# Two-layer trunk with gated convolution, differential attention, feed-forward and embedding gates

A Trainium2 kernel in Tile, and a series of changes to it. Each change is traced through the code, then its result is given.

The kernel keeps the activations as eight resident chunks `h[c]` of 128 channels by 512 tokens and streams one weight tile after another through `weight()`, which splits each into a high and a low part for the three matmuls of `mm3`. Matmuls accumulate in PSUM tiles of the tags `mm`, `sc` and `tp`, with 4, 2 and 2 slots, and the vector and scalar engines evacuate the results and, with GPSIMD, normalise and gate them. The first layer is a gated depthwise convolution with a layer norm, the second is causal differential attention cut into `stage_s`, `stage_t`, `stage_a` and `stage_o`, and each layer ends in `ffn` and `ple`. The first three attention stages are drawn from one list and interleaved with the projections that surround them. Tile derives the semaphores from the code order of reads and writes, and a tile whose tag has no free slot waits until an earlier tile of that tag has had its last reader.

## The inputs

The reference program's inputs, by name, type and shape:

~~~text
x: float32 [1, 512, 1024]
p: float32 [2, 1, 512, 256]
conv_norm_g: float32 [1, 1024]
conv_w_pw1: float32 [1, 1024, 2048]
conv_b_pw1: float32 [1, 2048]
conv_dw_w: float32 [1, 31, 1024]
conv_dw_b: float32 [1, 1024]
conv_ln_g: float32 [1, 1024]
conv_ln_b: float32 [1, 1024]
conv_w_pw2: float32 [1, 1024, 1024]
conv_b_pw2: float32 [1, 1024]
attn_norm_g: float32 [1, 1024]
attn_w_qkv: float32 [1, 1024, 3072]
attn_q_norm_g: float32 [1, 64]
attn_k_norm_g: float32 [1, 64]
attn_lambda_q1: float32 [1, 64]
attn_lambda_k1: float32 [1, 64]
attn_lambda_q2: float32 [1, 64]
attn_lambda_k2: float32 [1, 64]
attn_sub_norm_g: float32 [1, 128]
attn_w_o: float32 [1, 1024, 1024]
rel_bias: float32 [32, 8]
ffn_norm_g: float32 [2, 1024]
ffn_w_gate: float32 [2, 1024, 2816]
ffn_w_up: float32 [2, 1024, 2816]
ffn_w_down: float32 [2, 2816, 1024]
ple_norm_g: float32 [2, 1024]
ple_w_gate: float32 [2, 1024, 1024]
ple_w_proj: float32 [2, 256, 1024]
~~~

## The kernel

This version passes the check below.

~~~python
import math
from functools import partial
from contextlib import ExitStack
import numpy as np
import concourse.bass as bass
import concourse.tile as tile
from concourse import mybir
from concourse._compat import with_exitstack
from concourse.masks import make_identity
F32 = mybir.dt.float32
F32R = mybir.dt.float32r
AF = mybir.ActivationFunctionType
ALU = mybir.AluOpType
AX = mybir.AxisListType
PSUM = bass.MemoryType.PSUM
DRAM = bass.MemoryType.DRAM
P = 128
S = 512
D = 1024
NC = D // P
NH = 8
DH = 64
KW = 31
DFF = 2816
FC = DFF // P
PARTS = [(0, 8), (8, 8), (16, 6)]
EPS = 1e-6
LAMBDA_INIT = 0.8 - 0.6 * math.exp(-0.3 * 1)
NEG = -1.0e30
RW = 640
VEC = {}
_at = 0
for _n, _c in (
    ("conv_g", 8), ("b_pw1", 16), ("dw_b", 8), ("ln_g", 8), ("ln_b", 8), ("b_pw2", 8),
    ("attn_g", 8), ("ffn_g0", 8), ("ffn_g1", 8), ("ple_g0", 8), ("ple_g1", 8),
    ("sub_g", 1), ("q_g", 1), ("k_g", 1), ("dw_w", 8 * KW),
):
    VEC[_n] = (_at, _c)
    _at += _c
NV = _at
N_PW1, N_PROJ, N_PW2, N_PLE, N_V, N_QK, N_WO = 16, 2, 8, 8, 8, 16, 8
N_FFN = sum(2 * n + NC for _, n in PARTS)
PE_TAPS = (0, 5, 5, 6, 6, 7, 10, 18)
POOL_TAPS = (12, 11, 11, 11, 11, 11, 10, 5)
@with_exitstack
def trunk(ctx, tc, xT, pT, wts, vec, rel, onehot, lamv, out):
    nc = tc.nc
    V, A, G, T = nc.vector, nc.scalar, nc.gpsimd, nc.tensor
    pool = ctx.enter_context(tc.tile_pool(name="sb", bufs=1))
    psum = ctx.enter_context(tc.tile_pool(name="ps", bufs=1, space=PSUM))
    dram = ctx.enter_context(tc.tile_pool(name="dr", bufs=1, space=DRAM))
    uid = [0]
    def sb(shape, tag, bufs, dt=F32):
        uid[0] += 1
        return pool.tile(shape, dt, tag=tag, name=f"{tag}_{uid[0]}", bufs=bufs)
    def ps(tag, bufs, shape=(P, S)):
        uid[0] += 1
        return psum.tile(list(shape), F32, tag=tag, name=f"{tag}_{uid[0]}", bufs=bufs)
    mm = lambda: ps("mm", 4)
    sc = lambda: ps("sc", 2)
    tp = lambda: ps("tp", 2)
    wk = lambda dt=F32, shape=(P, S): sb(list(shape), "wk", 4, dt)
    big = lambda dt=F32, shape=(P, S): sb(list(shape), "big", 5, dt)
    f = lambda ap: ap.bitcast(F32)
    vt = sb([P, NV], "vec", 1)
    NVA = VEC["dw_w"][0]
    nc.scalar.dma_start(vt[:, :NVA], vec[:, :NVA])
    def col(name, i=0):
        a, _ = VEC[name]
        return vt[:, a + i : a + i + 1]
    ident = sb([P, P], "ident", 1)
    make_identity(nc, ident)
    ones = sb([P, P], "ones", 1)
    V.memset(ones, 1.0)
    mhalf = sb([P, 8], "mhalf", 1)
    V.memset(mhalf, -0.5)
    wnext = [0]
    def weight(n=1024, pieces=1, between=()):
        i = wnext[0]
        wnext[0] += 1
        raw = sb([P, 1024], "wraw", 2)
        hi = sb([P, 1024], "whi", 4, F32R)
        lo = sb([P, 1024], "wlo", 4, F32R)
        for k in range(pieces):
            cut = slice(k * n // pieces, (k + 1) * n // pieces)
            nc.sync.dma_start(raw[:, cut], wts[i, :, cut])
            if k < len(between):
                between[k]()
            A.copy(hi[:, cut], raw[:, cut])
            V.tensor_tensor(lo[:, cut], raw[:, cut], f(hi[:, cut]), ALU.subtract)
        return hi, lo
    def mm3(acc, a, b, first, last):
        (ah, al), (bh, bl) = a, b
        T.matmul(acc, al, bh, start=first, stop=False)
        T.matmul(acc, ah, bl, start=False, stop=False)
        T.matmul(acc, ah, bh, start=False, stop=last)
    def wpart(w, k):
        return tuple(t[:, k * P : (k + 1) * P] for t in w)
    def both(t):
        return t[0], t[1]
    h = [sb([P, S], f"h{c}", 1) for c in range(NC)]
    def split_scaled(src, scale, hi, lo):
        A.activation(hi, src, AF.Copy, scale=scale)
        V.scalar_tensor_tensor(lo, src, scale, f(hi), ALU.mult, ALU.subtract)
    class Norm:
        def __init__(self, g, acc_engine=None):
            self.g, self.u, self.acc = g, [], sb([P, S], "acc", 1)
            self.eng = acc_engine or G
        def chunk(self, c):
            hi = sb([P, S], f"A{2 * c}", 1, F32R)
            lo = sb([P, S], f"A{2 * c + 1}", 1, F32R)
            split_scaled(h[c], col(self.g, c), hi, lo)
            self.u.append((hi, lo))
            if c == 0:
                A.activation(self.acc, h[c], AF.Square)
            else:
                sq = wk()
                A.activation(sq, h[c], AF.Square)
                self.eng.tensor_tensor(self.acc, self.acc, sq, ALU.add)
        def columns(self):
            t = tp()
            for b in range(4):
                T.matmul(t[:, b : b + 1], self.acc[:, b * P : (b + 1) * P], ones[:, 0:1], start=True, stop=True)
            return rsqrt_cols(t[:, 0:4], 4, 1.0 / D)
        def rows(self):
            r = sb([P, S], "rb", 1)
            A.copy(r, to_rows(self.columns()))
            return r
    def rsqrt_cols(src, n, inv):
        v = sb([P, 8], "v8", 2)
        V.tensor_scalar(v[:, :n], src, inv, EPS, ALU.mult, ALU.add)
        r = sb([P, 8], "r8", 2)
        G.tensor_tensor(r[:, :n], v[:, :n], mhalf[:, :n], ALU.pow)
        return r[:, :n]
    def to_rows(r):
        dg = wk()
        V.tensor_tensor(
            dg.rearrange("p (b t) -> p b t", b=4),
            ident.unsqueeze(1).to_broadcast([P, 4, P]),
            r.unsqueeze(2).to_broadcast([P, 4, P]),
            ALU.mult,
        )
        t = tp()
        T.matmul(t, ones, dg, start=True, stop=True)
        return t
    norm = Norm("conv_g")
    def load(c):
        return lambda: nc.sync.dma_start(h[c], xT[c])
    w0 = weight(pieces=2, between=(load(0),))
    norm.chunk(0)
    w1 = weight(pieces=2, between=(load(1), load(2)))
    pairs = [(w1, w0)]
    for c in range(3, NC):
        load(c)()
    nc.sync.dma_start(vt[:, NVA:], vec[:, NVA:])
    for c in range(1, NC):
        norm.chunk(c)
    NPE = max(PE_TAPS)
    dwh = sb([P, NC, NPE], "dwh", 1, F32R)
    dwl = sb([P, NC, NPE], "dwl", 1, F32R)
    dww = vt[:, VEC["dw_w"][0] : VEC["dw_w"][0] + NC * KW].rearrange("p (c j) -> p c j", c=NC)[:, :, 0:NPE]
    A.copy(dwh, dww)
    V.tensor_tensor(dwl, dww, f(dwh), ALU.subtract)
    def pfeatures(layer):
        raw = sb([P, 1024], "wraw", 2)
        nc.sync.dma_start(raw, pT[layer])
        hi, lo = sb([P, 1024], "C1", 2, F32R), sb([P, 1024], "C2", 2, F32R)
        A.copy(hi, raw)
        V.tensor_tensor(lo, raw, f(hi), ALU.subtract)
        return hi, lo
    def project(ph, m, w, o, step=lambda: None):
        acc = mm()
        for k in range(2):
            mm3(
                acc,
                wpart(w, 2 * (m % 4) + k),
                tuple(t[:, k * S : (k + 1) * S] for t in ph),
                k == 0,
                k == 1,
            )
            step()
        A.copy(o, acc)
        return o
    y = []
    PAD = KW - 1
    ups = {}
    accs = {}
    dgs = [0]
    parts = {}
    rb = None
    tmean = None
    def half(w):
        acc = mm()
        for k in range(NC):
            mm3(acc, wpart(w, k), norm.u[k], k == 0, k == NC - 1)
        return acc
    def wt(c, j):
        return col("dw_w", c * KW + j)
    def pe_taps(c):
        acc = accs[c] = sc()
        if not PE_TAPS[c]:
            return
        uh, ul = parts[c]
        for j in range(PE_TAPS[c]):
            if j % 2 == 0:
                dg = sb([P, 4, P], f"D{dgs[0] % 8}", 1, F32R)
                dgs[0] += 1
            dh, dl = dg[:, j % 2 * 2], dg[:, j % 2 * 2 + 1]
            A.activation(dh, ident, AF.Copy, scale=f(dwh[:, c, j : j + 1]))
            A.activation(dl, ident, AF.Copy, scale=f(dwl[:, c, j : j + 1]))
            mm3(
                acc, (dh, dl), (uh[:, j : j + S], ul[:, j : j + S]),
                j == 0, j == PE_TAPS[c] - 1,
            )
    def other_taps(c):
        up, acc = ups[c], accs[c]
        tap = lambda j: up[:, j : j + S]
        a, b = PE_TAPS[c], PE_TAPS[c] + POOL_TAPS[c]
        pacc = wk()
        for j in range(a, b):
            if j == a:
                A.activation(pacc, tap(j), AF.Identity, scale=wt(c, j), bias=col("dw_b", c))
            else:
                pr = sb([P, S], f"C{2 + j % 2}", 2)
                A.activation(pr, tap(j), AF.Copy, scale=wt(c, j))
                G.tensor_tensor(pacc, pacc, pr, ALU.add)
        if not a:
            V.tensor_scalar(acc, tap(b), wt(c, b), None, ALU.mult)
            b += 1
        for j in range(b, KW):
            V.scalar_tensor_tensor(acc, tap(j), wt(c, j), acc, ALU.mult, ALU.add)
        yc = sb([P, S], f"B{c}", 1)
        V.tensor_tensor(yc, acc, pacc, ALU.add)
        y.append(yc)
    def mean(c):
        T.matmul(tmean, ones, y[c], start=(c == 0), stop=(c == NC - 1))
    for c in range(NC):
        wa, wg = pairs[c]
        if c == 0:
            pg, pa = half(wg), half(wa)
            rb = norm.rows()
            tmean = tp()
        if c + 1 < NC:
            pairs.append((weight(), weight())[::-1])
        if c > 0:
            pg = half(wg)
            pe_taps(c - 1)
            pa = half(wa)
        tg, ta = big(), big()
        V.tensor_tensor(tg, pg, rb, ALU.mult)
        A.activation(tg, tg, AF.Sigmoid, bias=col("b_pw1", 8 + c))
        V.tensor_tensor(ta, pa, rb, ALU.mult)
        up = ups[c] = sb([P, S + PAD], f"C{c % 2}", 2)
        G.memset(up[:, :PAD], 0.0)
        V.scalar_tensor_tensor(up[:, PAD:], ta, col("b_pw1", c), tg, ALU.add, ALU.mult)
        if PE_TAPS[c]:
            parts[c] = sb([P, S + PAD], "wth", 2, F32R), sb([P, S + PAD], "wtl", 2, F32R)
            A.copy(parts[c][0], up)
            V.tensor_tensor(parts[c][1], up, f(parts[c][0]), ALU.subtract)
        if c > 0:
            other_taps(c - 1)
        if c > 1:
            mean(c - 2)
    pe_taps(NC - 1)
    mean(NC - 2)
    other_taps(NC - 1)
    mean(NC - 1)
    tvar = sc()
    for c in range(NC):
        V.scalar_tensor_tensor(y[c], tmean, -1.0 / D, y[c], ALU.mult, ALU.add)
        sq = wk()
        A.activation(sq, y[c], AF.Square)
        T.matmul(tvar, ones, sq, start=(c == 0), stop=(c == NC - 1))
    vs = sb([P, 8], "v8", 2)
    junk = wk()
    for b in range(4):
        V.tensor_tensor_reduce(
            out=junk[:, b * P : (b + 1) * P], in0=tvar[:, b * P : (b + 1) * P], in1=ident,
            scale=1.0, scalar=0.0, op0=ALU.mult, op1=ALU.add, accum_out=vs[:, b : b + 1],
        )
    lrow = to_rows(rsqrt_cols(vs[:, 0:4], 4, 1.0 / D))
    pp = []
    ph = pfeatures(0)
    for m in range(NC):
        if m % 4 == 0:
            w = weight()
        pp.append(project(ph, m, w, sb([P, S], f"D{m}", 1)))
    z = []
    for c in range(NC):
        V.tensor_tensor(y[c], y[c], lrow, ALU.mult)
        A.activation(y[c], y[c], AF.Silu, scale=col("ln_g", c), bias=col("ln_b", c))
        hi = sb([P, S], f"A{2 * c}", 1, F32R)
        lo = sb([P, S], f"A{2 * c + 1}", 1, F32R)
        A.copy(hi, y[c])
        V.tensor_tensor(lo, y[c], f(hi), ALU.subtract)
        z.append((hi, lo))
    def linear(n_in, src, consume, group0=1, before=None, after=None):
        m = 0
        while m < NC:
            g = group0 if m == 0 else 1
            ws = [weight(n_in * P) for _ in range(g)]
            accs = [mm() for _ in range(g)]
            for k in range(n_in):
                if before:
                    before(k)
                for w_, a_ in zip(ws, accs):
                    mm3(a_, wpart(w_, k), src[k], k == 0, k == n_in - 1)
                    if after:
                        after()
            for i in range(g):
                consume(m + i, accs[i])
            m += g
    norm = Norm("ffn_g0")
    def add_conv(m, acc):
        V.scalar_tensor_tensor(h[m], acc, col("b_pw2", m), h[m], ALU.add, ALU.add)
        norm.chunk(m)
    linear(NC, z, add_conv, 3)
    def ffn(norm, after):
        rb = None
        for at, (f0, n) in enumerate(PARTS):
            hid = []
            for i in range(n):
                wg, wu = weight(), weight()
                pg, pu = mm(), mm()
                for k in range(NC):
                    mm3(pg, wpart(wg, k), norm.u[k], k == 0, k == NC - 1)
                for k in range(NC):
                    mm3(pu, wpart(wu, k), norm.u[k], k == 0, k == NC - 1)
                if rb is None:
                    rb = norm.rows()
                tg, tu = big(), big()
                V.tensor_tensor(tg, pg, rb, ALU.mult)
                A.activation(tg, tg, AF.Silu)
                V.tensor_tensor(tu, pu, rb, ALU.mult)
                V.tensor_tensor(tu, tu, tg, ALU.mult)
                hl = sb([P, 2, S], f"B{i}", 1, F32R)
                A.copy(hl[:, 0], tu)
                V.tensor_tensor(hl[:, 1], tu, f(hl[:, 0]), ALU.subtract)
                hid.append((hl[:, 0], hl[:, 1]))
            def add(m, acc):
                V.tensor_tensor(h[m], acc, h[m], ALU.add)
                if at == len(PARTS) - 1:
                    after.chunk(m)
            linear(n, hid, add, 2)
    def ple(norm, pp, after):
        rb = []
        def gate(m, acc):
            if not rb:
                rb.append(norm.rows())
            t = big()
            V.tensor_tensor(t, acc, rb[0], ALU.mult)
            A.activation(t, t, AF.Sigmoid)
            V.tensor_tensor(t, t, pp[m], ALU.mult)
            V.tensor_tensor(h[m], h[m], t, ALU.add)
            after(m)
        linear(NC, norm.u, gate)
    n2 = Norm("ple_g0")
    ffn(norm, n2)
    norm = Norm("attn_g")
    ple(n2, pp, norm.chunk)
    rl = sb([33, NH], "rl", 1)
    V.memset(rl, 1.0)
    nc.scalar.dma_start(rl[0:32, :], rel)
    oh = sb([33, RW], "C0", 2)
    nc.scalar.dma_start(oh, onehot)
    brow = sb([NH, RW], "C1", 2)
    for k in range(2):
        t = tp()
        T.matmul(t[0:NH, 0 : RW // 2], rl, oh[:, k * (RW // 2) : (k + 1) * (RW // 2)], start=True, stop=True)
        V.tensor_copy(brow[:, k * (RW // 2) : (k + 1) * (RW // 2)], t[0:NH, 0 : RW // 2])
    scr = dram.tile([NH, RW], F32, tag="scr", name="scr")
    nc.scalar.dma_start(scr, brow)
    def bias(hd):
        b = sb([P, S], "bias", 2)
        nc.scalar.dma_start(b, bass.AP(scr.tensor, scr.offset + hd * RW, [[1, P], [1, S]]))
        return b
    lv = wk(F32, (P, 4, DH))
    nc.scalar.dma_start(lv, bass.AP(lamv.tensor, lamv.offset, [[0, P], [DH, 4], [1, DH]]))
    V.tensor_tensor(lv[:, 0:2], lv[:, 0:2], lv[:, 2:4], ALU.mult)
    lam = sb([P, 4], "lam", 1)
    V.tensor_reduce(out=lam[:, 0:2], in_=lv[:, 0:2], op=ALU.add, axis=AX.X)
    A.activation(lam[:, 0:2], lam[:, 0:2], AF.Exp)
    V.tensor_tensor(lam[:, 2:3], lam[:, 1:2], lam[:, 0:1], ALU.subtract)
    V.tensor_scalar(lam[:, 3:4], lam[:, 2:3], -LAMBDA_INIT, None, ALU.add)
    mlam = lam[:, 3:4]
    gains = sb([P, 2], "gains", 1)
    V.tensor_scalar(gains[:, 0:1], col("q_g"), float(DH) ** -0.5, None, ALU.mult)
    V.tensor_scalar(gains[:, 1:2], col("sub_g"), 1.0 - LAMBDA_INIT, None, ALU.mult)
    u = norm.u
    rcol = [None]
    def slab():
        ws = [weight() for _ in range(4)]
        return [
            tuple(t[:, j * S : (j + 1) * S] for t in ws[k])
            for k in range(4)
            for j in range(2)
        ]
    def tokens(ws, tb, between=()):
        acc = mm()
        for k in range(NC):
            a = tuple(t[:, tb * P : (tb + 1) * P] for t in u[k])
            mm3(acc, a, ws[k], k == 0, k == NC - 1)
            if k < len(between):
                between[k]()
        if rcol[0] is None:
            r = sb([P, 4], "rcol", 1)
            V.tensor_copy(r, norm.columns())
            rcol[0] = r
        return acc, rcol[0][:, tb : tb + 1]
    val = {}
    for s in range(2):
        ws = slab()
        for tb in range(4):
            acc, r = tokens(ws, tb)
            vt_ = sb([P, 4, 2, P], f"B{4 * s + tb}", 1, F32R)
            a3 = acc.rearrange("p (h d) -> p h d", h=4)
            A.activation(vt_[:, :, 0, :], a3, AF.Copy, scale=r)
            V.scalar_tensor_tensor(vt_[:, :, 1, :], a3, r, f(vt_[:, :, 0, :]), ALU.mult, ALU.subtract)
            for i in range(4):
                val[4 * s + i, tb] = vt_[:, i].rearrange("p a d -> p (a d)")
    qk = {}
    def unit(pair, ws, tb, between):
        if tb == 0:
            qk[pair] = [sb([P, 2, S], f"C{i}", 2, F32R) for i in range(4)]
        acc, r = tokens(ws, tb, between)
        q = big()
        A.activation(q, acc, AF.Copy, scale=r)
        sq = wk()
        G.tensor_tensor(sq, q, q, ALU.mult)
        ss = sb([P, 8], "v8", 2)
        V.tensor_reduce(out=ss, in_=sq.rearrange("p (g d) -> p g d", g=8), op=ALU.add, axis=AX.X)
        rs = rsqrt_cols(ss, 8, 1.0 / DH)
        q3 = q.rearrange("p (g d) -> p g d", g=8)
        G.tensor_tensor(q3, q3, rs.unsqueeze(2).to_broadcast([P, 8, DH]), ALU.mult)
        return pair, tb, q
    def unit_end(pair, tb, q):
        qh, ql, kh, kl = qk[pair]
        t = tp()
        for i in range(4):
            T.transpose(t[:, i * P : (i + 1) * P], q[:, i * P : (i + 1) * P], ident)
        t4 = t.rearrange("p (h c t) -> p h c t", h=2, c=2)
        for c, g, hi, lo in ((0, gains[:, 0:1], qh, ql), (1, col("k_g"), kh, kl)):
            cut = slice(tb * P, (tb + 1) * P)
            A.activation(hi[:, :, cut], t4[:, :, c], AF.Copy, scale=g)
            V.scalar_tensor_tensor(lo[:, :, cut], t4[:, :, c], g, f(hi[:, :, cut]), ALU.mult, ALU.subtract)
    biases = {}
    state = {}
    def stage_s(hd, qb):
        if qb == 0:
            biases[hd] = bias(hd)
        b = biases[hd]
        n = (qb + 1) * P
        brev = bass.AP(b.tensor, b.offset + (S - 1) - (S - n), [list(b.ap[0]), [-1, n]])
        qh, ql, kh, kl = qk[hd // 2]
        i = hd % 2
        es, st = [], sb([P, 8], "st", 4)
        for c in range(2):
            rows = slice(c * DH, (c + 1) * DH)
            cut = slice(qb * P, (qb + 1) * P)
            acc = sc()
            mm3(
                acc[:, :n],
                (qh[rows, i, cut], ql[rows, i, cut]),
                (kh[rows, i, 0:n], kl[rows, i, 0:n]),
                True, True,
            )
            e = big()
            V.tensor_tensor_reduce(
                out=e[:, :n], in0=acc[:, :n], in1=brev, scale=-1.0, scalar=3.0e38,
                op0=ALU.add, op1=ALU.min, accum_out=st[:, c : c + 1],
            )
            A.activation(e[:, :n], e[:, :n], AF.Exp, scale=-1.0, bias=st[:, c : c + 1], accum_out=st[:, 2 + c : 3 + c])
            es.append(e)
        V.reciprocal(st[:, 4:6], st[:, 2:4])
        V.tensor_tensor(st[:, 6:7], st[:, 5:6], mlam, ALU.mult)
        V.tensor_scalar(es[1][:, :n], es[1][:, :n], st[:, 6:7], None, ALU.mult)
        V.scalar_tensor_tensor(es[0][:, :n], es[0][:, :n], st[:, 4:5], es[1][:, :n], ALU.mult, ALU.add)
        state[hd, qb] = es[0]
    def stage_t(hd, qb):
        w_ = state[hd, qb]
        n = (qb + 1) * P
        t = tp()
        for k in range(qb + 1):
            T.transpose(t[:, k * P : (k + 1) * P], w_[:, k * P : (k + 1) * P], ident)
        hi, lo = sb([P, S], "wth", 2, F32R), sb([P, S], "wtl", 2, F32R)
        A.copy(hi[:, :n], t[:, :n])
        V.tensor_tensor(lo[:, :n], t[:, :n], f(hi[:, :n]), ALU.subtract)
        state[hd, qb] = hi, lo
    oacc = {}
    osb = {}
    def stage_a(hd, qb):
        if qb % 2 == 0:
            oacc[hd, qb // 2] = mm()
        o = oacc[hd, qb // 2][:, (qb % 2) * 2 * P : (qb % 2 + 1) * 2 * P]
        hi, lo = state[hd, qb]
        for k in range(qb + 1):
            cut = slice(k * P, (k + 1) * P)
            T.matmul(o, hi[:, cut], val[hd, k], start=(k == 0), stop=False)
            T.matmul(o[:, 0:P], lo[:, cut], val[hd, k][:, 0:P], start=False, stop=(k == qb))
        if qb % 2 == 1:
            if qb == 1:
                osb[hd] = sb([P, S], f"D{hd}", 1)
            half = osb[hd][:, (qb // 2) * 2 * P : (qb // 2 + 1) * 2 * P].rearrange("p (a d) -> p a d", a=2)
            t4 = oacc[hd, qb // 2].rearrange("p (a c d) -> p a c d", a=2, c=2)
            A.copy(half, t4[:, :, 1])
            V.tensor_tensor(half, t4[:, :, 0], half, ALU.add)
        if qb == 3:
            o_ = osb[hd]
            sq = wk()
            A.activation(sq, o_, AF.Square)
            ss = sb([P, 8], "v8", 2)
            V.tensor_reduce(out=ss[:, 0:4], in_=sq.rearrange("p (g d) -> p g d", g=4), op=ALU.add, axis=AX.X)
            rs = rsqrt_cols(ss[:, 0:4], 4, 1.0 / P)
            o3 = o_.rearrange("p (g d) -> p g d", g=4)
            G.tensor_tensor(o3, o3, rs.unsqueeze(2).to_broadcast([P, 4, P]), ALU.mult)
    ot = {}
    def stage_o(hd):
        t = tp()
        for i in range(4):
            T.transpose(t[:, i * P : (i + 1) * P], osb[hd][:, i * P : (i + 1) * P], ident)
        hi = sb([P, S], f"A{2 * hd}", 1, F32R)
        lo = sb([P, S], f"A{2 * hd + 1}", 1, F32R)
        split_scaled(t, gains[:, 1:2], hi, lo)
        ot[hd] = (hi, lo)
    todo = [(hd, qb) for hd in range(NH) for qb in range(4)]
    stages = []
    for n in range(len(todo) + 3):
        for stage, at in ((stage_s, n), (stage_t, n - 2), (stage_a, n - 3)):
            if 0 <= at < len(todo):
                stages.append((n, partial(stage, *todo[at])))
    def take(n):
        got, stages[:n] = [s for _, s in stages[:n]], []
        return got
    waiting = None
    for pair in range(4):
        ws = slab()
        for tb in range(4):
            between = take(6) if 4 * pair + tb > 4 else []
            if waiting:
                between.append(partial(unit_end, *waiting))
            waiting = unit(pair, ws, tb, between)
    unit_end(*waiting)
    done = [0]
    def step():
        if stages:
            n, s = stages.pop(0)
            s()
        else:
            n = 99
        while done[0] < NH and (n - 6) // 4 > done[0]:
            stage_o(done[0])
            done[0] += 1
    ph = pfeatures(1)
    pp = []
    for m in range(NC):
        if m % 4 == 0:
            w = weight()
        step()
        if m < 4:
            o = sb([P, S], f"D{m}", 1)
        elif m % 2 == 0:
            o2 = sb([P, 2, S], "C0" if m == 4 else "C3", 2)
            o = o2[:, 0]
        else:
            o = o2[:, 1]
        pp.append(project(ph, m, w, o, step))
    def heads_until(k):
        while done[0] <= k:
            step()
    norm = Norm("ffn_g1")
    def add_attn(m, acc):
        V.tensor_tensor(h[m], acc, h[m], ALU.add)
        norm.chunk(m)
    linear(NC, ot, add_attn, 2, heads_until, step)
    n2 = Norm("ple_g1")
    ffn(norm, n2)
    def store(m):
        nc.sync.dma_start(out[m], h[m])
    ple(n2, pp, store)
def _stationary(w):
    k, n = w.shape
    return w.reshape(k // P, P, n // P, P).transpose(2, 1, 0, 3).reshape(n // P, P, k)
def _moving(w):
    return w.reshape(4, 2, P, S).transpose(0, 2, 1, 3).reshape(4, P, 2 * S)
def _onehot():
    i = np.arange(RW)
    n = i - (P - 1)
    m = np.maximum(n, 1).astype(np.float32)
    large = 16 + (np.log(m / np.float32(16)) / np.float32(math.log(8)) * np.float32(16)).astype(np.int32)
    b = np.where(n < 16, np.maximum(n, 0), np.minimum(large, 31))
    oh = np.zeros((33, RW), np.float32)
    keep = n >= 0
    oh[b[keep], i[keep]] = 1.0
    oh[32, ~keep] = NEG
    return oh
def _layout(a):
    def pad(t):
        return np.concatenate([t, np.zeros(t.shape[:2] + (1024 - t.shape[2],), t.dtype)], 2) if t.shape[2] < 1024 else t
    tiles = []
    pw1 = _stationary(a["conv_w_pw1"][0])
    for c in range(NC):
        tiles += [pw1[8 + c], pw1[c]]
    def proj(i):
        t = _stationary(a["ple_w_proj"][i])
        return [t[4 * j : 4 * j + 4].transpose(1, 0, 2).reshape(P, 1024) for j in range(2)]
    def ffn(i):
        g, u = _stationary(a["ffn_w_gate"][i]), _stationary(a["ffn_w_up"][i])
        r = []
        for f0, n in PARTS:
            for c in range(f0, f0 + n):
                r += [g[c], u[c]]
            r += list(pad(_stationary(a["ffn_w_down"][i][f0 * P : (f0 + n) * P])))
        return r
    tiles += proj(0)
    tiles += list(_stationary(a["conv_w_pw2"][0]))
    tiles += ffn(0)
    tiles += list(_stationary(a["ple_w_gate"][0]))
    qkv = a["attn_w_qkv"][0]
    for s in range(2):
        tiles += list(_moving(qkv[:, 2 * D + s * S : 2 * D + (s + 1) * S]))
    for pr in range(4):
        cols = []
        for hd in (2 * pr, 2 * pr + 1):
            cols += [qkv[:, hd * P : (hd + 1) * P], qkv[:, D + hd * P : D + (hd + 1) * P]]
        tiles += list(_moving(np.concatenate(cols, 1)))
    tiles += proj(1)
    tiles += list(_stationary(a["attn_w_o"][0]))
    tiles += ffn(1)
    tiles += list(_stationary(a["ple_w_gate"][1]))
    def chunks(v):
        return v.reshape(-1, P).T
    vecs = {
        "conv_g": a["conv_norm_g"][0], "b_pw1": a["conv_b_pw1"][0], "dw_b": a["conv_dw_b"][0],
        "ln_g": a["conv_ln_g"][0], "ln_b": a["conv_ln_b"][0], "b_pw2": a["conv_b_pw2"][0],
        "attn_g": a["attn_norm_g"][0], "ffn_g0": a["ffn_norm_g"][0], "ffn_g1": a["ffn_norm_g"][1],
        "ple_g0": a["ple_norm_g"][0], "ple_g1": a["ple_norm_g"][1], "sub_g": a["attn_sub_norm_g"][0],
        "q_g": np.tile(a["attn_q_norm_g"][0], 2), "k_g": np.tile(a["attn_k_norm_g"][0], 2),
    }
    cols = [chunks(vecs[n]) for n in VEC if n != "dw_w"]
    cols.append(a["conv_dw_w"][0].T.reshape(NC, P, KW).transpose(1, 0, 2).reshape(P, NC * KW))
    return {
        "xT": a["x"][0].T.reshape(NC, P, S),
        "pT": a["p"][:, 0].transpose(0, 2, 1).reshape(2, 2, P, S).transpose(0, 2, 1, 3).reshape(2, P, 2 * S),
        "wts": np.stack(tiles),
        "vec": np.concatenate(cols, 1),
        "rel": a["rel_bias"],
        "onehot": _onehot(),
        "lamv": np.stack([a[f"attn_lambda_{n}"][0] for n in ("q1", "q2", "k1", "k2")]),
    }
def kernel(**inputs):
    import concourse.bacc as bacc
    from concourse.bass_utils import run_bass_kernel_spmd
    arrays = {k: np.ascontiguousarray(v) for k, v in _layout({k: np.asarray(v) for k, v in inputs.items()}).items()}
    nc = bacc.Bacc("TRN2", target_bir_lowering=False, num_devices=1)
    ins = {
        k: nc.dram_tensor(f"in_{k}", v.shape, mybir.dt.from_np(v.dtype), kind="ExternalInput").ap()
        for k, v in arrays.items()
    }
    out = nc.dram_tensor("out_t", (NC, P, S), F32, kind="ExternalOutput").ap()
    with tile.TileContext(nc) as tc:
        trunk(tc, *ins.values(), out)
    r = run_bass_kernel_spmd(nc, [{f"in_{k}": v for k, v in arrays.items()}], core_ids=[0])
    got = np.asarray(r.results[0]["out_t"])
    return np.ascontiguousarray(got.reshape(D, S).T)[None]
~~~

## The check

Each version is built for the chip and then run in the instruction-level simulator with its race detector on. The run must end, and the outputs must be finite and agree with the reference within bounds. A version can fail by a data race (a PSUM bank conflict among them), a semaphore race, a deadlock, NaN or inf, wrong values, a read of memory that it has not written, or a refusal by the build. The simulator fills memory that was never written with NaN and refuses most reads of bytes that still belong to an earlier tile. Tile gives a tile its slot at its first write; tiles of one tag take their slots in the order in which the code first writes them, while other ready work may be reordered; a deadlock over slots is found when the kernel is built.

## Change 1, to the kernel above

~~~diff
--- before.py
+++ after.py
@@ -40,6 +40,7 @@
 NV = _at
 N_PW1, N_PROJ, N_PW2, N_PLE, N_V, N_QK, N_WO = 16, 2, 8, 8, 8, 16, 8
 N_FFN = sum(2 * n + NC for _, n in PARTS)
+SHIFT = 2
 PE_TAPS = (0, 5, 5, 6, 6, 7, 10, 18)
 POOL_TAPS = (12, 11, 11, 11, 11, 11, 10, 5)
 @with_exitstack
@@ -93,7 +94,7 @@
         (ah, al), (bh, bl) = a, b
         T.matmul(acc, al, bh, start=first, stop=False)
         T.matmul(acc, ah, bl, start=False, stop=False)
-        T.matmul(acc, ah, bh, start=False, stop=last)
+        return T.matmul(acc, ah, bh, start=False, stop=last)
     def wpart(w, k):
         return tuple(t[:, k * P : (k + 1) * P] for t in w)
     def both(t):
@@ -187,8 +188,8 @@
     accs = {}
     dgs = [0]
     parts = {}
+    last_tap = [None]
     rb = None
-    tmean = None
     def half(w):
         acc = mm()
         for k in range(NC):
@@ -208,10 +209,13 @@
             dh, dl = dg[:, j % 2 * 2], dg[:, j % 2 * 2 + 1]
             A.activation(dh, ident, AF.Copy, scale=f(dwh[:, c, j : j + 1]))
             A.activation(dl, ident, AF.Copy, scale=f(dwl[:, c, j : j + 1]))
-            mm3(
+            last_tap[0] = mm3(
                 acc, (dh, dl), (uh[:, j : j + S], ul[:, j : j + S]),
-                j == 0, j == PE_TAPS[c] - 1,
+                j == 0, j == PE_TAPS[c] - 1 and c < SHIFT,
             )
+        if c >= SHIFT:
+            T.matmul(acc, one1, shift[0], start=False, stop=False)
+            last_tap[0] = T.matmul(acc, one1, shift[1], start=False, stop=True)
     def other_taps(c):
         up, acc = ups[c], accs[c]
         tap = lambda j: up[:, j : j + S]
@@ -232,14 +236,35 @@
         yc = sb([P, S], f"B{c}", 1)
         V.tensor_tensor(yc, acc, pacc, ALU.add)
         y.append(yc)
-    def mean(c):
-        T.matmul(tmean, ones, y[c], start=(c == 0), stop=(c == NC - 1))
+    one1 = sb([1, P], "one1", 1, F32R)
+    A.copy(one1, ones[0:1, :])
+    shift = sb([1, S], "bias", 2, F32R), sb([1, S], "bias", 2, F32R)
+    sums = {}
+    def moments(c):
+        if c == 0:
+            t = sums["first"] = tp()
+            T.matmul(t, ones, y[0], start=True, stop=True)
+            A.activation(shift[0], t[0:1, :], AF.Copy, scale=-1.0 / P)
+            V.scalar_tensor_tensor(shift[1], t[0:1, :], -1.0 / P, f(shift[0]), ALU.mult, ALU.subtract)
+        if c < SHIFT:
+            V.scalar_tensor_tensor(y[c], sums["first"], -1.0 / P, y[c], ALU.mult, ALU.add)
+        if c < SHIFT - 1:
+            return
+        for i in range(SHIFT) if c == SHIFT - 1 else (c,):
+            if i == 0:
+                sums["sq"] = tp()
+            if i == 1:
+                sums["mean"] = tp()
+            sq = wk()
+            A.activation(sq, y[i], AF.Square)
+            if i > 0:
+                T.matmul(sums["mean"], ones, y[i], start=(i == 1), stop=(i == NC - 1))
+            T.matmul(sums["sq"], ones, sq, start=(i == 0), stop=(i == NC - 1))
     for c in range(NC):
         wa, wg = pairs[c]
         if c == 0:
             pg, pa = half(wg), half(wa)
             rb = norm.rows()
-            tmean = tp()
         if c + 1 < NC:
             pairs.append((weight(), weight())[::-1])
         if c > 0:
@@ -260,31 +285,34 @@
         if c > 0:
             other_taps(c - 1)
         if c > 1:
-            mean(c - 2)
+            with tc.issue_after(last_tap[0].ins):
+                moments(c - 2)
     pe_taps(NC - 1)
-    mean(NC - 2)
+    with tc.issue_after(last_tap[0].ins):
+        moments(NC - 2)
     other_taps(NC - 1)
-    mean(NC - 1)
-    tvar = sc()
-    for c in range(NC):
-        V.scalar_tensor_tensor(y[c], tmean, -1.0 / D, y[c], ALU.mult, ALU.add)
-        sq = wk()
-        A.activation(sq, y[c], AF.Square)
-        T.matmul(tvar, ones, sq, start=(c == 0), stop=(c == NC - 1))
+    moments(NC - 1)
     vs = sb([P, 8], "v8", 2)
     junk = wk()
-    for b in range(4):
-        V.tensor_tensor_reduce(
-            out=junk[:, b * P : (b + 1) * P], in0=tvar[:, b * P : (b + 1) * P], in1=ident,
-            scale=1.0, scalar=0.0, op0=ALU.mult, op1=ALU.add, accum_out=vs[:, b : b + 1],
-        )
-    lrow = to_rows(rsqrt_cols(vs[:, 0:4], 4, 1.0 / D))
+    for at, t in ((4, sums["mean"]), (0, sums["sq"])):
+        for b in range(4):
+            last_sum = V.tensor_tensor_reduce(
+                out=junk[:, b * P : (b + 1) * P], in0=t[:, b * P : (b + 1) * P], in1=ident,
+                scale=1.0 / D, scalar=0.0, op0=ALU.mult, op1=ALU.add, accum_out=vs[:, at + b : at + b + 1],
+            )
+    V.tensor_tensor(vs[:, 4:8], vs[:, 4:8], vs[:, 4:8], ALU.mult)
+    V.tensor_tensor(vs[:, 0:4], vs[:, 0:4], vs[:, 4:8], ALU.subtract)
+    lrow = to_rows(rsqrt_cols(vs[:, 0:4], 4, 1.0))
+    with tc.issue_after(last_sum.ins):
+        for c in range(NC):
+            V.scalar_tensor_tensor(y[c], sums["mean"], -1.0 / D, y[c], ALU.mult, ALU.add)
     pp = []
     ph = pfeatures(0)
     for m in range(NC):
         if m % 4 == 0:
             w = weight()
-        pp.append(project(ph, m, w, sb([P, S], f"D{m}", 1)))
+        with tc.issue_after(last_tap[0].ins):
+            pp.append(project(ph, m, w, sb([P, S], f"D{m}", 1)))
     z = []
     for c in range(NC):
         V.tensor_tensor(y[c], y[c], lrow, ALU.mult)
@@ -400,7 +428,7 @@
         for k in range(NC):
             a = tuple(t[:, tb * P : (tb + 1) * P] for t in u[k])
             mm3(acc, a, ws[k], k == 0, k == NC - 1)
-            if k < len(between):
+            if k < len(between) and between[k]:
                 between[k]()
         if rcol[0] is None:
             r = sb([P, 4], "rcol", 1)
@@ -535,7 +563,7 @@
     for pair in range(4):
         ws = slab()
         for tb in range(4):
-            between = take(6) if 4 * pair + tb > 4 else []
+            between = take(6) if 4 * pair + tb > 4 else [None] * 6
             if waiting:
                 between.append(partial(unit_end, *waiting))
             waiting = unit(pair, ws, tb, between)
@@ -657,7 +685,7 @@
         for k, v in arrays.items()
     }
     out = nc.dram_tensor("out_t", (NC, P, S), F32, kind="ExternalOutput").ap()
-    with tile.TileContext(nc) as tc:
+    with tile.TileContext(nc, schedule_with_timeline_sim=True) as tc:
         trunk(tc, *ins.values(), out)
     r = run_bass_kernel_spmd(nc, [{f"in_{k}": v for k, v in arrays.items()}], core_ids=[0])
     got = np.asarray(r.results[0]["out_t"])
~~~

The change replaces the two-pass layer-norm statistics with shifted sums of y and its square, accumulated by moments in and just after the convolution loop, and adds ordering edges and another scheduling option. Two things are to be checked: whether every y[c] carries the same per-token shift exactly once before it is squared, and whether sums["first"], sums["sq"], sums["mean"] and the tile of to_rows fit the two tp slots.

`other_taps(c)` forms `y[c]` from `acc` and `pacc`, so a term added to `acc` enters `y[c]` once. `moments(0)` writes both `shift` tiles at `c == 2`. `pe_taps(2)`, called at `c == 3`, reads them first, and chunks 2 to 7 each add the two parts once. Chunks 0 and 1 skip those matmuls; under `if c < SHIFT:` each has `sums["first"]` over `P` subtracted once, before `AF.Square`. Chunk 0 less its own mean sums to zero, so `sums["mean"]` may start at `i == 1`.

`tp` has two slots. `sums["first"]` is last read by the subtraction into `y[1]`. `sums["sq"]` can take the other slot, and `sums["mean"]`, first written after it, takes the one left free. All reductions of `sums["sq"]` precede `to_rows`, whose tile reuses that slot beside `sums["mean"]`.

The Trainium skill's page "PSUM — Partial Sum Buffer" limits a first matmul's clearing to its 2 KiB bank; each tile is 512 floats, one bank, so the open groups stay apart. Every `issue_after` edge points to an earlier instruction.

Verdict: it passes the check.

Result: the version passed the check.

## Change 2, on top of change 1

~~~diff
--- before.py
+++ after.py
@@ -127,9 +127,10 @@
             r = sb([P, S], "rb", 1)
             A.copy(r, to_rows(self.columns()))
             return r
+    last_v = [None]
     def rsqrt_cols(src, n, inv):
         v = sb([P, 8], "v8", 2)
-        V.tensor_scalar(v[:, :n], src, inv, EPS, ALU.mult, ALU.add)
+        last_v[0] = V.tensor_scalar(v[:, :n], src, inv, EPS, ALU.mult, ALU.add)
         r = sb([P, 8], "r8", 2)
         G.tensor_tensor(r[:, :n], v[:, :n], mhalf[:, :n], ALU.pow)
         return r[:, :n]
@@ -284,11 +285,14 @@
             V.tensor_tensor(parts[c][1], up, f(parts[c][0]), ALU.subtract)
         if c > 0:
             other_taps(c - 1)
-        if c > 1:
+        if c == 2:
+            moments(0)
+        elif c > 3:
             with tc.issue_after(last_tap[0].ins):
-                moments(c - 2)
+                moments(c - 3)
     pe_taps(NC - 1)
     with tc.issue_after(last_tap[0].ins):
+        moments(NC - 3)
         moments(NC - 2)
     other_taps(NC - 1)
     moments(NC - 1)
@@ -296,14 +300,14 @@
     junk = wk()
     for at, t in ((4, sums["mean"]), (0, sums["sq"])):
         for b in range(4):
-            last_sum = V.tensor_tensor_reduce(
+            V.tensor_tensor_reduce(
                 out=junk[:, b * P : (b + 1) * P], in0=t[:, b * P : (b + 1) * P], in1=ident,
                 scale=1.0 / D, scalar=0.0, op0=ALU.mult, op1=ALU.add, accum_out=vs[:, at + b : at + b + 1],
             )
     V.tensor_tensor(vs[:, 4:8], vs[:, 4:8], vs[:, 4:8], ALU.mult)
     V.tensor_tensor(vs[:, 0:4], vs[:, 0:4], vs[:, 4:8], ALU.subtract)
     lrow = to_rows(rsqrt_cols(vs[:, 0:4], 4, 1.0))
-    with tc.issue_after(last_sum.ins):
+    with tc.issue_after(last_v[0].ins):
         for c in range(NC):
             V.scalar_tensor_tensor(y[c], sums["mean"], -1.0 / D, y[c], ALU.mult, ALU.add)
     pp = []
@@ -314,14 +318,15 @@
         with tc.issue_after(last_tap[0].ins):
             pp.append(project(ph, m, w, sb([P, S], f"D{m}", 1)))
     z = []
-    for c in range(NC):
-        V.tensor_tensor(y[c], y[c], lrow, ALU.mult)
-        A.activation(y[c], y[c], AF.Silu, scale=col("ln_g", c), bias=col("ln_b", c))
-        hi = sb([P, S], f"A{2 * c}", 1, F32R)
-        lo = sb([P, S], f"A{2 * c + 1}", 1, F32R)
-        A.copy(hi, y[c])
-        V.tensor_tensor(lo, y[c], f(hi), ALU.subtract)
-        z.append((hi, lo))
+    with tc.manual_schedule(engines={V.engine, A.engine}):
+        for c in range(NC + 2):
+            if c < NC:
+                V.tensor_tensor(y[c], y[c], lrow, ALU.mult)
+                A.activation(y[c], y[c], AF.Silu, scale=col("ln_g", c), bias=col("ln_b", c))
+                z.append((sb([P, S], f"A{2 * c}", 1, F32R), sb([P, S], f"A{2 * c + 1}", 1, F32R)))
+                A.copy(z[c][0], y[c])
+            if c >= 2:
+                V.tensor_tensor(z[c - 2][1], y[c - 2], f(z[c - 2][0]), ALU.subtract)
     def linear(n_in, src, consume, group0=1, before=None, after=None):
         m = 0
         while m < NC:
@@ -342,7 +347,8 @@
     def add_conv(m, acc):
         V.scalar_tensor_tensor(h[m], acc, col("b_pw2", m), h[m], ALU.add, ALU.add)
         norm.chunk(m)
-    linear(NC, z, add_conv, 3)
+    with tc.issue_after(last_v[0].ins):
+        linear(NC, z, add_conv, 3)
     def ffn(norm, after):
         rb = None
         for at, (f0, n) in enumerate(PARTS):
~~~

The change delays most moments calls by one chunk, ties later vector work to last_v, and places the Silu and split loop in a manual schedule with the low-part subtraction two chunks behind. Two things are to be checked: whether shift is written before the first pe_taps that reads it, and whether the fixed vector and scalar order puts every producer of y[c] and z[c] before its readers.

`other_taps(0)` fills `y[0]` at `c == 1`, and `moments(0)` runs at `c == 2`, writing `shift[0]` on the scalar engine and `shift[1]` on the vector engine. `pe_taps(1)` lies below `SHIFT`, so the first reader is `pe_taps(2)` at `c == 3`, and Tile sees write before read. The remaining calls are 1 to 4 at `c` 4 to 7, then 5, 6 and 7, each after its `y` is appended.

In the manual block the vector order is multiply 0, 1, 2, subtract 0, multiply 3, subtract 1, up to multiply 7, subtract 5, 6, 7. The scalar order is Silu then copy for each chunk. The Trainium skill's page "PSUM — Partial Sum Buffer" calls both queues strict FIFO, so no entry may wait on a later one. Subtract `c` needs copy `c`, that needs Silu `c`, and that needs multiply `c`, placed two iterations earlier.

The `A` tags were last read by `half`, which needs nothing from the block. `last_v` reads only the layer-norm sums and needs nothing traced after it, so edges behind it close no circle.

Verdict: it passes the check.

Result: the version passed the check.

## Change 3, on top of change 2

~~~diff
--- before.py
+++ after.py
@@ -285,9 +285,7 @@
             V.tensor_tensor(parts[c][1], up, f(parts[c][0]), ALU.subtract)
         if c > 0:
             other_taps(c - 1)
-        if c == 2:
-            moments(0)
-        elif c > 3:
+        if c > 2:
             with tc.issue_after(last_tap[0].ins):
                 moments(c - 3)
     pe_taps(NC - 1)
~~~

The change drops the separate moments(0) call at the third chunk, so that every moments call in the loop runs three chunks behind and under issue_after. Two things are to be checked: whether moments runs once for each chunk after its y[c] is filled, and whether both shift tiles are written before the first pe_taps that uses them as matmul operands.

Inside the loop `c` 3 to 7 gives `moments` the arguments 0 to 4, and the lines after it give `NC - 3`, `NC - 2` and `NC - 1`, which are 5, 6 and 7. That is eight calls, one per chunk. `y[0]` is appended by `other_taps(0)` at `c == 1`, `y[4]` at `c == 5`, and `y[7]` just before `moments(NC - 1)`, so the first place holds.

At `c == 3` the body calls `pe_taps(c - 1)` above `moments(c - 3)`. Since 2 is not below `SHIFT`, `pe_taps(2)` issues `T.matmul(acc, one1, shift[0], start=False, stop=False)`. The only writers of `shift` are the two lines in `moments(0)`, traced further down in that same iteration. Tile follows code order and makes those writes wait for the read.

The edge agrees: `last_tap[0]` is by then the `shift[1]` matmul of `pe_taps(2)`, and the `sums["first"]` matmul that feeds `shift` is queued behind it. The `pe_taps(2)` matmul therefore reads a `bias` tile that nothing has written.

Verdict: it reads memory that it has not written, or goes out of bounds.

Result: the version read memory that it had not written, or went out of bounds.

~~~text
RuntimeError: Attempt to read data for sbuf tensor bias_46_170 (id: 51) accessed memory that's uninitialized
~~~

## Change 4, to the kernel above

~~~diff
--- before.py
+++ after.py
@@ -162,8 +162,8 @@
     A.copy(dwh, dww)
     V.tensor_tensor(dwl, dww, f(dwh), ALU.subtract)
     def pfeatures(layer):
-        raw = sb([P, 1024], "wraw", 2)
-        nc.sync.dma_start(raw, pT[layer])
+        raw = sb([P, 1024], "C0", 2)
+        nc.scalar.dma_start(raw, pT[layer])
         hi, lo = sb([P, 1024], "C1", 2, F32R), sb([P, 1024], "C2", 2, F32R)
         A.copy(hi, raw)
         V.tensor_tensor(lo, raw, f(hi), ALU.subtract)
@@ -294,19 +294,15 @@
         A.copy(hi, y[c])
         V.tensor_tensor(lo, y[c], f(hi), ALU.subtract)
         z.append((hi, lo))
-    def linear(n_in, src, consume, group0=1, before=None, after=None):
+    def linear(n_in, src, consume, group0=1):
         m = 0
         while m < NC:
             g = group0 if m == 0 else 1
             ws = [weight(n_in * P) for _ in range(g)]
             accs = [mm() for _ in range(g)]
             for k in range(n_in):
-                if before:
-                    before(k)
                 for w_, a_ in zip(ws, accs):
                     mm3(a_, wpart(w_, k), src[k], k == 0, k == n_in - 1)
-                    if after:
-                        after()
             for i in range(g):
                 consume(m + i, accs[i])
             m += g
@@ -542,11 +538,10 @@
     unit_end(*waiting)
     done = [0]
     def step():
-        if stages:
-            n, s = stages.pop(0)
-            s()
-        else:
-            n = 99
+        if not stages:
+            return
+        n, s = stages.pop(0)
+        s()
         while done[0] < NH and (n - 6) // 4 > done[0]:
             stage_o(done[0])
             done[0] += 1
@@ -556,22 +551,16 @@
         if m % 4 == 0:
             w = weight()
         step()
-        if m < 4:
-            o = sb([P, S], f"D{m}", 1)
-        elif m % 2 == 0:
-            o2 = sb([P, 2, S], "C0" if m == 4 else "C3", 2)
-            o = o2[:, 0]
-        else:
-            o = o2[:, 1]
-        pp.append(project(ph, m, w, o, step))
-    def heads_until(k):
-        while done[0] <= k:
-            step()
+        pp.append(project(ph, m, w, sb([P, S], f"D{m}", 1), step))
+    while stages:
+        step()
+    for hd in range(done[0], NH):
+        stage_o(hd)
     norm = Norm("ffn_g1")
     def add_attn(m, acc):
         V.tensor_tensor(h[m], acc, h[m], ALU.add)
         norm.chunk(m)
-    linear(NC, ot, add_attn, 2, heads_until, step)
+    linear(NC, [ot[hd] for hd in range(NH)], add_attn, 4)
     n2 = Norm("ple_g1")
     ffn(norm, n2)
     def store(m):
~~~

The change loads pfeatures through C0 on the scalar queue, puts all eight second-layer pp tiles in the D tags, and finishes the attention stages before an output projection opening with four groups. Two things are to be checked: whether a C0 slot can be freed for raw in pfeatures(1), and whether each osb[hd] is first written before the pp tile sharing its D tag.

Tag `C0` has two slots, and before `pfeatures(1)` they hold the `qh` tiles of pairs 2 and 3. Pair 2 is last read by `stage_s(5, 3)`, entry 65 of `stages`. The units with `4 * pair + tb > 4` are 11, and `take(6)` issues 66 entries, so that read is already traced and `raw` gets a slot.

Of 96 entries 30 remain. The loop over `m` makes three `step()` calls per pass, so `pp[m]` is copied out after 66 + 3(m + 1) entries. `osb[6]` is first written at entry 82, before `pp[6]` at 87. `osb[7]` is first written by `stage_a(7, 1)`, entry 93, but `pp[7]` is written after 90 and takes the single slot of `D7`.

`pp[7]` is freed by its multiply in the last `ple`. That needs `ffn`, which needs the output projection, which reads `ot[7]`. `stage_o(7)` makes `ot[7]` from `osb[7]`, and `osb[7]` waits for `D7`. The circle is closed, and later `mm` and weight tiles pile up behind it.

Verdict: it deadlocks.

Result: the version deadlocked.

~~~text
DeadlockException: Deadlock detected!
Tile whi_1452_7270 (needed by I-7273, InstTensorCopy from kernel.py::89) is waiting for a slot of tag 'whi' of pool 'sb' (bufs=4); all of that tag's slots are held by whi_1425_7116, whi_1428_7122, whi_1431_7128, whi_1434_7134.
Tile D7_1408_7058 (needed by I-7059, InstTensorCopy from kernel.py::501) is waiting for a slot of tag 'D7' of pool 'sb' (bufs=1); all of that tag's slots are held by D7_1394_7008.
Tile wraw_1465_7347 (needed by I-7350, InstDMACopy from kernel.py::86) is waiting for a slot of tag 'wraw' of pool 'sb' (bufs=2); all of that tag's slots are held by wraw_1451_7269, wraw_1458_7308.
[cut]
~~~

## Change 5, to the kernel above

~~~diff
--- before.py
+++ after.py
@@ -197,15 +197,15 @@
     def wt(c, j):
         return col("dw_w", c * KW + j)
     def pe_taps(c):
+        up = ups[c]
         acc = accs[c] = sc()
-        if not PE_TAPS[c]:
-            return
-        uh, ul = parts[c]
+        uh = sb([P, S + PAD], "wth", 2, F32R)
+        ul = sb([P, S + PAD], "wtl", 2, F32R)
+        A.copy(uh, up)
+        V.tensor_tensor(ul, up, f(uh), ALU.subtract)
         for j in range(PE_TAPS[c]):
-            if j % 2 == 0:
-                dg = sb([P, 4, P], f"D{dgs[0] % 8}", 1, F32R)
-                dgs[0] += 1
-            dh, dl = dg[:, j % 2 * 2], dg[:, j % 2 * 2 + 1]
+            dg = sb([P, 4, P], "bias", 2, F32R)
+            dh, dl = dg[:, 0], dg[:, 1]
             A.activation(dh, ident, AF.Copy, scale=f(dwh[:, c, j : j + 1]))
             A.activation(dl, ident, AF.Copy, scale=f(dwl[:, c, j : j + 1]))
             mm3(
@@ -221,12 +221,9 @@
             if j == a:
                 A.activation(pacc, tap(j), AF.Identity, scale=wt(c, j), bias=col("dw_b", c))
             else:
-                pr = sb([P, S], f"C{2 + j % 2}", 2)
+                pr = big()
                 A.activation(pr, tap(j), AF.Copy, scale=wt(c, j))
                 G.tensor_tensor(pacc, pacc, pr, ALU.add)
-        if not a:
-            V.tensor_scalar(acc, tap(b), wt(c, b), None, ALU.mult)
-            b += 1
         for j in range(b, KW):
             V.scalar_tensor_tensor(acc, tap(j), wt(c, j), acc, ALU.mult, ALU.add)
         yc = sb([P, S], f"B{c}", 1)
@@ -236,16 +233,15 @@
         T.matmul(tmean, ones, y[c], start=(c == 0), stop=(c == NC - 1))
     for c in range(NC):
         wa, wg = pairs[c]
+        if c + 1 < NC:
+            pairs.append((weight(), weight()))
+        pg = half(wg)
+        if c > 0:
+            pe_taps(c - 1)
+        pa = half(wa)
         if c == 0:
-            pg, pa = half(wg), half(wa)
             rb = norm.rows()
             tmean = tp()
-        if c + 1 < NC:
-            pairs.append((weight(), weight())[::-1])
-        if c > 0:
-            pg = half(wg)
-            pe_taps(c - 1)
-            pa = half(wa)
         tg, ta = big(), big()
         V.tensor_tensor(tg, pg, rb, ALU.mult)
         A.activation(tg, tg, AF.Sigmoid, bias=col("b_pw1", 8 + c))
~~~

The change adds a wth and wtl split in pe_taps, takes dg from bias and pr from big, drops the zero-tap branches, and fetches each weight pair unreversed before the matmuls. Two things are to be checked: whether acc holds written data before other_taps accumulates onto it for every chunk, and whether wa and wg receive the tiles that _layout stores for value and gate.

`PE_TAPS[0]` is 0 and `POOL_TAPS[0]` is 12. `pe_taps(0)`, called at `c == 1`, takes `acc = accs[c] = sc()`, fills `uh` and `ul`, and then loops zero times, so no matmul writes `acc`. In `other_taps(0)` `a` is 0 and `b` is 12; taps 0 to 11 go into `pacc`. The next instruction on `acc` is `V.scalar_tensor_tensor(acc, tap(j), wt(c, j), acc, ALU.mult, ALU.add)` with `j` equal to 12, which takes `acc` as its addend. No instruction has written that `sc` tile, so the vector engine reads unwritten PSUM. For chunks 1 to 7 the tap with `j == 0` starts the accumulation and the place holds.

`_layout` stores `[pw1[8 + c], pw1[c]]`, gate first. `pairs = [(w1, w0)]` is right for chunk 0, but `(weight(), weight())` gives `wa` the gate tile and `wg` the value tile for chunks 1 to 7. This second fault only changes values, seen when outputs are compared; the unwritten read stops the simulator inside chunk 0's taps, before that comparison.

Verdict: it reads memory that it has not written, or goes out of bounds.

Result: the version read memory that it had not written, or went out of bounds.

~~~text
RuntimeError: Attempt to read data for psum tensor sc_70_291 (id: 7) accessed memory that's uninitialized
~~~
